# A change to a kernel

A Trainium2 kernel in raw Bass. Each change is traced through the code before it is run; then its result is given, and at the end why.

## The inputs

From the reference program:

~~~python
D_MODEL = 2048
BATCH = 1
SEQ = 256
DEPTH = 1
PLE_DIM = 256
EPS = 1e-6
GM_CHUNK = 128
GM_GROUP_DIM = 128
GM_GROUPS = D_MODEL // 256
GM_WIDTH = GM_GROUPS * GM_GROUP_DIM
DN_HEAD_DIM = 128
DN_HEADS = D_MODEL // DN_HEAD_DIM
DN_WIDTH = DN_HEADS * DN_HEAD_DIM
DN_CONV = 4
DN_CHUNK = 64
D_FF = ((-(-(8 * D_MODEL) // 3) + 255) // 256) * 256
IN_SIZES = (2 * GM_WIDTH, 3 * DN_WIDTH, DN_WIDTH, DN_HEADS, DN_HEADS, 2 * D_MODEL)
IN_WIDTH = sum(IN_SIZES)
IN_SPLIT_POINTS = tuple(int(c) for c in np.cumsum(IN_SIZES)[:-1])
kernel_name = "hybrid_gmlp_gated_deltanet_block"
~~~

The reference program's inputs, by name, type and shape:

~~~text
x: float32 [1, 256, 2048]
p: float32 [1, 1, 256, 256]
norm_mix: float32 [1, 2048]
w_in: float32 [1, 2048, 14368]
gm_v_norm: float32 [1, 1024]
gm_w_s: float32 [1, 8, 128, 128]
gm_b_s: float32 [1, 8, 128]
dn_conv_w: float32 [1, 4, 6144]
dn_a_log: float32 [1, 16]
dn_dt_bias: float32 [1, 16]
dn_out_norm: float32 [1, 128]
w_branch_a: float32 [1, 1024, 2048]
w_branch_b: float32 [1, 2048, 2048]
w_out: float32 [1, 2048, 2048]
norm_ffn: float32 [1, 2048]
w_gate_up: float32 [1, 2048, 11264]
w_down: float32 [1, 5632, 2048]
ple_norm: float32 [1, 2048]
w_ple_gate: float32 [1, 2048, 2048]
w_ple_proj: float32 [1, 256, 2048]
norm_final: float32 [2048]
~~~

## The kernel

This version passes the check below. Parts that the changes do not touch are left out, as marked.

~~~python
import numpy as np
import concourse.bass as bass
from concourse import mybir
F32 = mybir.dt.float32
F32R = mybir.dt.float32r
ACT = mybir.ActivationFunctionType
ALU = mybir.AluOpType
ds = bass.ds
P = 128
SEQ = 256
D = 2048
TILES = SEQ // P
KD = D // P
HEADS = 16
GROUP = 4
NGROUPS = HEADS // GROUP
GM = 1024
GMT = GM // P
FF = 5632
KF = FF // P
PLE = 256
COLS = 512
HALF_K = 2
RING = 4
LEAD = 3
EPS = 1e-6
BIG = 1e30
HID = D // P // HALF_K
HGM = GM // P // HALF_K
HFF = KF // HALF_K
NB = D // COLS
FB = FF // COLS
BLK_U, BLK_V, BLK_Q, BLK_K, BLK_DV, BLK_Z, BLK_GA, BLK_GB = 0, 2, 4, 8, 12, 16, 20, 24
C_MIX, C_FFN, C_PLE, C_FIN, C_GMV, C_DNO, C_CONV = 0, 16, 32, 48, 64, 72, 73
NCOL = C_CONV + 4 * 48
PLAN = [("qkv", 4, 3 * HID, (2, 1)), ("uv", 1, 4 * HID, (2, 2)), ("z", 2, 2 * HID, (1, 1)),
# ... lines 37 to 44 left out
TOTAL = _h
def half_of(phase, i, n):
    return H0[phase] + PER[phase] * i + n
def use_of(phase, i, buf, n):
    base, per = U0[phase]
    return base[buf] + per[buf] * i + n
def build(nc, win, wba, wa, wb, wo, wgu, wd, wpg, wpp, xT_d, pT_d, cols_d, hv_d, gmw_d, gmb_d, out_d):
    scratch_m = nc.dram_tensor("inv_in", (8, 4, 32, 32), F32, kind="Internal").ap()
    scratch_x = nc.dram_tensor("inv_out", (8, 4, 8, 4, 32), F32, kind="Internal").ap()
    cursor = [(nc.sbuf_base + 63) // 64 * 64]
    def at(name, shape, dt, offset=None):
        size = int(np.prod(shape[1:])) * 4
        if offset is None:
            offset = cursor[0]
            cursor[0] += (size + 31) // 32 * 32
        return nc.alloc_sbuf_tensor_at(name, shape, dt, offset=offset)
    def sem(name):
        return nc.alloc_semaphore(name)
# ... lines 63 to 70 left out
    def shared(name, shape, dt, kib):
        return at(name, shape, dt, offset=region + int(kib * 1024))
    oT = shared("oT", [P, HEADS, SEQ], F32, 0)
    conv = [shared(f"conv_{c}", [P, GROUP, SEQ], F32, 16 + 4 * n) for n, c in enumerate("qkv")]
    kn = shared("kn", [P, GROUP, SEQ], F32, 32)
# ... lines 76 to 119 left out
    ones = at("ones", [P, P], F32)
    R = at("R", [P, SEQ], F32)
    Rt = at("Rt", [P, SEQ], F32)
    hv = at("hv", [48, 3], F32)
    tok = at("tok", [P, 5, TILES, HEADS], F32)
    selg = at("selg", [48, GROUP], F32)
    length = at("length", [P, 3, 8], F32)
    rcol = at("rcol", [P, TILES], F32)
    vsum = at("vsum", [P, 2, TILES], F32)
    vrms = at("vrms", [P, TILES], F32)
    sqsum = at("sqsum", [P, 2, SEQ], F32)
    t = [at(f"t{n}", [P, GROUP, SEQ], F32) for n in range(3)]
    pre_at = cursor[0]
    pre = at("pre", [P, GROUP, SEQ + 4], F32)
    phi = at("phi", [P, PLE // P, SEQ], F32R, offset=pre_at)
    plo = at("plo", [P, PLE // P, SEQ], F32R, offset=pre_at + 2048)
    acc = [nc.alloc_psum_tensor(f"acc{n}", [P, 2, COLS], F32) for n in range(2)]
    ps = [nc.alloc_psum_tensor(f"ps{n}", [P, 2, COLS], F32) for n in range(2)]
    psf = [x[:].rearrange("p a n -> p (a n)") for x in ps]
    def heads(flat, width):
        return flat.rearrange("p (h n) -> p h n", n=width)
    accv = [heads(a[:].rearrange("p a n -> p (a n)"), SEQ) for a in acc]
    psv = [heads(x, SEQ) for x in psf]
# ... lines 143 to 148 left out
    consts_made, wba_scaled = sem("consts_made"), sem("wba_scaled")
    sq_added, sq_summed, mean_inv, r_done = sem("sq_added"), sem("sq_summed"), sem("mean_inv"), sem("r_done")
    x0_gain, x0_sq, x0_hi, x0_lo = sem("x0_gain"), sem("x0_sq"), sem("x0_hi"), sem("x0_lo")
    ba_out, rcol_out, rcol_done = sem("ba_out"), sem("rcol_out"), sem("rcol_done")
    ba_dve, ba_act, tok_T, tok_done = sem("ba_dve"), sem("ba_act"), sem("tok_T"), sem("tok_done")
    tok_eg = sem("tok_eg")
    pre_done, conv_mac, conv_done, conv_silu = sem("pre_done"), sem("conv_mac"), sem("conv_done"), sem("conv_silu")
    convv_silu = sem("convv_silu")
    qk_sq, sel_done, g_out = sem("qk_sq"), sem("sel_done"), sem("g_out")
    qk_len, qk_mean, k_inv, k_rooted, k_diag_done, k_rows_out = (sem("qk_len"), sem("qk_mean"), sem("k_inv"), sem("k_rooted"),
                                                                 sem("k_diag_done"), sem("k_rows_out"))
    k_normed, diff_done, decay_done, qdec_done = sem("k_normed"), sem("diff_done"), sem("decay_done"), sem("qdec_done")
    gram_m_out, gram_q_out, negm_done, qkT_done = sem("gram_m_out"), sem("gram_q_out"), sem("negm_done"), sem("qkT_done")
    kT_out, vT_out, k_scaled, v_scaled = sem("kT_out"), sem("vT_out"), sem("k_scaled"), sem("v_scaled")
    m_stored, m_in, x_inv, x_stored, invT_placed, inv_zero = (sem("m_stored"), sem("m_in"), sem("x_inv"), sem("x_stored"),
                                                           sem("invT_placed"), sem("inv_zero"))
    g_copied, exp_done = sem("g_copied"), sem("exp_done")
    merge_out, merge_act, merge_dve = sem("merge_out"), sem("merge_act"), sem("merge_dve")
    delta_out, delta_act, delta_dve = sem("delta_out"), sem("delta_act"), sem("delta_dve")
    o_len, o_mean, o_root, o_diag, o_rows, ps_free = (sem("o_len"), sem("o_mean"), sem("o_root"), sem("o_diag"), sem("o_rows"),
# ... lines 169 to 182 left out
    def load_half(sp, src, row, h, n):
        if not (isinstance(h, int) and h < RING):
            sp.wait_ge(lo_done, h - RING + 1)
        sp.dma_start(raw[:, n % RING], src[ds(row, P), :].rearrange("p (k n) -> p k n", k=HALF_K)).then_inc(raw_in[n % RING], 16)
    def split_hi(act, phase, i, n):
        h, s = half_of(phase, i, n + LEAD), (n + LEAD) % RING
        if isinstance(h, int) and h >= TOTAL:
            return
        act.wait_ge(raw_in[s], i * (16 * PER[phase] // RING) + 16 * (H0[phase] // RING + (n + LEAD) // RING + 1))
        if not (isinstance(h, int) and h < RING):
            act.wait_ge(half_used, h - RING + 1)
        nc.scalar.activation(whi[:, s], raw[:, s], ACT.Copy).then_inc(hi_done, 1)
    def split_lo(dve, phase, i, n):
        h, s = half_of(phase, i, n + LEAD), (n + LEAD) % RING
        if isinstance(h, int) and h >= TOTAL:
            return
        dve.wait_ge(hi_done, h + 1)
        nc.vector.tensor_tensor(wlo[:, s], raw[:, s], whi[:, s].bitcast(F32), ALU.subtract).then_inc(lo_done, 1)
# ... lines 201 to 221 left out
    def acc_free(pe, phase, i, buf, n):
        u = use_of(phase, i, buf, n)
        if not (isinstance(u, int) and u == 0):
            pe.wait_ge(acc_read[buf], u)
    def acc_full(eng, phase, i, end):
        eng.wait_ge(half_used, half_of(phase, i, end))
    def carry_wait(eng):
        eng.sem_inc(waits_carried, 1)
    def bc(ap, n):
        return ap.unsqueeze(2).to_broadcast([ap.shape[0], ap.shape[1], n])
    def over(r, n):
        return r.unsqueeze(1).to_broadcast([r.shape[0], n, r.shape[1]])
    def piece(ap, j):
        return ap[:, 2 * j:2 * j + 2]
    def tiles(ap, blk, j):
        return ap[:, ds(4 * blk + 2 * j, 2)]
    with nc.Block() as block:
# ... lines 239 to 246 left out
            def w_in_block(phase, i, blk, n0, skip=0):
                for n in range(skip, HID):
                    load_half(sp, win, (blk * HID + n) * P, half_of(phase, i, n0 + n), n0 + n)
# ... lines 250 to 293 left out
        def _(pool):
            g = nc.gpsimd
            def chain(ins, value):
                ins.then_inc(pool_step, 1)
                pool.wait_ge(pool_step, value)
            g.memset(ones[:], 1.0).then_inc(consts_made, 1)
            chain(g.memset(ident[:], 0.0), 1)
            g.affine_select(out=ident[:], in_=ident[:], compare_op=ALU.not_equal, fill=1.0, base=0,
                            pattern=[[-1, P]], channel_multiplier=1).then_inc(consts_made, 1)
            chain(g.memset(mask_m[:], 0.0), 2)
            g.affine_select(out=mask_m[:], in_=mask_m[:], compare_op=ALU.is_gt, fill=BIG, base=0,
                            pattern=[[-1, P]], channel_multiplier=1).then_inc(consts_made, 1)
            chain(g.memset(mask_q[:], 0.0), 3)
            g.affine_select(out=mask_q[:], in_=mask_q[:], compare_op=ALU.is_ge, fill=-BIG, base=0,
                            pattern=[[1, P]], channel_multiplier=-1).then_inc(consts_made, 1)
            g.memset(bg[:], 0.0).then_inc(consts_made, 1)
            g.memset(pre[:, :, 0:4], 0.0).then_inc(consts_made, 1)
            chain(g.memset(sqsum[:], 0.0), 4)
            g.memset(inv[:], 0.0)
            g.memset(invT[:], 0.0).then_inc(inv_zero, 1)
            g.memset(blk_eye[:], 0.0).then_inc(eye_made, 1)
            pool.wait_ge(eye_made, 1)
            for q in range(4):
                g.memset(blk_eye[32 * q:32 * q + 32].rearrange("p i c -> p (i c)")[:, 8 * q:256:33], 1.0).then_inc(eye_made, 1)
                pool.wait_ge(eye_made, q + 2)
            for q in range(8):
                pool.wait_ge(x0_sq, q + 1)
                g.tensor_tensor(sqsum[:], sqsum[:], piece(t[1], q % 2), ALU.add).then_inc(sq_added, 1)
                pool.wait_ge(sq_added, q + 1)
            pool.wait_ge(cols_in, 16)
            pool.wait_ge(ba_in, 32)
            g.tensor_tensor(wba_sb[:], wba_sb[:], bc(cols[:, C_MIX:C_MIX + KD], 48), ALU.mult).then_inc(wba_scaled, 1)
            INV_STEPS = 63
# ... lines 327 to 356 left out
            def residual(n):
                s = res[n]
                pool.wait_ge(sq_summed, n + 1)
                g.memset(sqsum[:], 0.0).then_inc(s["added"], 1)
                pool.wait_ge(s["added"], 1)
                with pool.Fori(0, 2) as i:
                    for q in range(4):
                        pool.wait_ge(s["sq"], 4 * i + q + 1)
                        g.tensor_tensor(sqsum[:], sqsum[:], piece(t[1], q % 2), ALU.add).then_inc(s["added"], 1)
                        pool.wait_ge(s["added"], 4 * i + q + 2)
            residual(0)
# ... lines 368 to 374 left out
            for b in range(NB):
# ... lines 376 to 381 left out
                for j in range(2):
                    q = 2 * b + j
                    pool.wait_ge(ple_sq, q + 1)
                    if b < NB - 1:
                        g.tensor_tensor(sqsum[:], sqsum[:], piece(t[1], j), ALU.add).then_inc(sq_added, 1)
                    g.tensor_tensor(tiles(xT, b, j), tiles(xT, b, j),
                                    bc(cols[:, C_FIN + 4 * b + 2 * j:C_FIN + 4 * b + 2 * j + 2], SEQ), ALU.mult).then_inc(ple_gain, 1)
# ... lines 389 to 395 left out
        def _(pe):
            mm = nc.tensor.matmul
            def gemm(phase, i, n0, halves, buf, use, xhi, xlo, rows=False, after=None):
                acc_free(pe, phase, i, buf, use)
                for n in range(halves):
                    use_half(pe, phase, i, n0 + n, buf, n == 0, n == halves - 1, HALF_K * n, xhi, xlo, rows)
                    if after and n in after:
                        after[n]()
            def sum_squares(n):
                for k in range(2):
                    last = mm(psf[0][:, 0:SEQ], ones[:], sqsum[:, k], start=(k == 0), stop=(k == 1))
                last.then_inc(sq_summed, 1)
            def beta_a():
                pe.wait_ge(wba_scaled, 1)
                for k in range(KD):
                    last = mm(psf[1][0:48, 0:SEQ], wba_sb[:, k], xT[:, k], start=(k == 0), stop=(k == KD - 1))
                last.then_inc(ba_out, 1)
                pe.wait_ge(r_done, 1)
                for m in range(TILES):
                    last = mm(psf[0][:, COLS + m:COLS + m + 1], R[0:1, m * P:(m + 1) * P], ones[0:1, 0:1], start=True, stop=True)
                last.then_inc(rcol_out, 1)
            def tok_columns():
                pe.wait_ge(ba_act, 5)
                pe.wait_ge(ba_dve, 7)
                pe.wait_ge(rcol_done, 1)
                for m in range(TILES):
                    last = nc.tensor.transpose(psf[1][:, m * 80:m * 80 + 80], bg[:, m * P:(m + 1) * P], ident[0:80, 0:80])
                last.then_inc(tok_T, 1)
            def first_sum():
                pe.wait_ge(sq_added, 8)
                sum_squares(0)
            pe.wait_ge(consts_made, 6)
            def x_part(c):
                return lambda: pe.wait_ge(x0_lo, c + 1)
            x_part(0)()
            def tok_tile(ap, h, m):
                return ap[:, h, m * P:(m + 1) * P]
            def columns(src, n, signal):
                for h in range(GROUP):
                    for m in range(TILES):
                        c = 8 * n + 2 * h + m
                        last = mm(psf[0][:, c:c + 1], tok_tile(src, h, m), ones[:, 0:1], start=True, stop=True)
                last.then_inc(signal, 1)
            def rows(src, signal):
                for b in range(2):
                    last = mm(ps[0][:, b], ones[:], piece(src, b).rearrange("p h n -> p (h n)"), start=True, stop=True)
                last.then_inc(signal, 1)
            def k_columns(g):
                pe.wait_ge(qk_sq, 2 * g + 1)
                columns(t[1], 1, qk_len)
            def k_rows(g):
                pe.wait_ge(k_diag_done, g + 1)
                rows(t[1], k_rows_out)
            def q_columns(g):
                pe.wait_ge(qk_sq, 2 * g + 2)
                pe.wait_ge(ps_free, g + 1)
                columns(t[0], 0, qk_len)
            def g_rows(g):
                if isinstance(g, int):
                    pe.wait_ge(ps_free, 1)
                else:
                    pe.wait_ge(qkT_done, g)
                pe.wait_ge(sel_done, g + 1)
                for h in range(GROUP):
                    last = mm(psv[1][:, h], selg[32:48, h:h + 1].to_broadcast([16, P]), bg[32:48, :], start=True, stop=True)
                last.then_inc(g_out, 1)
            def gram_m(g):
                if isinstance(g, int):
                    pe.wait_ge(g_copied, 1)
                else:
                    pe.wait_ge(o_gained, g)
                    pe.wait_ge(delta_act, 3 * g)
                pe.wait_ge(k_normed, g + 1)
                for m in range(TILES):
                    for h in range(GROUP):
                        last = mm(psq[1][:, 4 * m + h], tok_tile(kn, h, m), tok_tile(kn, h, m), start=True, stop=True)
                last.then_inc(gram_m_out, 1)
            def transpose_k(g):
                pe.wait_ge(negm_done, g + 1)
                for m in range(TILES):
                    for h in range(GROUP):
                        last = nc.tensor.transpose(psq[1][:, 4 * m + h], tok_tile(kn, h, m), ident[:])
                last.then_inc(kT_out, 1)
            def gram_q(g):
                pe.wait_ge(conv_silu, 2 * g + 2)
                pe.wait_ge(k_scaled, 2 * g + 2)
                for m in range(TILES):
                    for h in range(GROUP):
                        last = mm(psq[1][:, 4 * m + h], tok_tile(kn, h, m), tok_tile(conv[0], h, m), start=True, stop=True)
                last.then_inc(gram_q_out, 1)
            def q_gram_columns(g):
                gram_q(g)
                q_columns(g)
            def last_rows(d):
                return NGROUPS if isinstance(d, int) else d + 2
            def transpose_v(d):
                pe.wait_ge(convv_silu, d + 1)
                pe.wait_ge(qkT_done, d + 1)
                pe.wait_ge(g_copied, last_rows(d))
                for m in range(TILES):
                    for h in range(GROUP):
                        last = nc.tensor.transpose(psq[1][:, 4 * m + h], tok_tile(conv[2], h, m), ident[:])
                last.then_inc(vT_out, 1)
            PAIRS = ((0, 32), (64, 96))
            def merge32_a(d):
                pe.wait_ge(diagT_in, 16 * (d + 1))
                pe.wait_ge(qk_mean, 2 * d + 2)
                carry_wait(pe)
                for a, (top, low) in enumerate(PAIRS):
                    for x in range(8):
                        last = mm(ps[0][top:top + 32, a, 32 * x:32 * x + 32], negm[low:low + 32, x, top:top + 32],
                                  diagT[low:low + 32, x], start=True, stop=True)
                last.then_inc(merge_out, 1)
            def merge32_b(d):
                pe.wait_ge(merge_act, 5 * d + 2)
                pe.wait_ge(diag_turned, d + 1)
                pe.wait_ge(v_scaled, 2 * d + 2)
                carry_wait(pe)
                for a, (top, low) in enumerate(PAIRS):
                    for x in range(8):
                        last = mm(ps[1][top:top + 32, a, 32 * x:32 * x + 32], diag[top:top + 32, x],
                                  p32[top:top + 32, x], start=True, stop=True)
                for x in range(8):
                    last = mm(ps[1][32:64, 0, 256 + 32 * x:288 + 32 * x], p32[0:32, x], diag[0:32, x], start=True, stop=True)
                last.then_inc(merge_out, 1)
            def merge64_a(d):
                pe.wait_ge(invT_placed, 4 * d + 4)
                pe.wait_ge(merge_dve, 4 * d + 2)
                pe.wait_ge(merge_act, 5 * d + 5)
                carry_wait(pe)
                for x in range(8):
                    last = mm(ps[0][0:64, 0, 64 * x:64 * x + 64], negm[64:128, x, 0:64], invT[64:128, x, 64:128], start=True, stop=True)
                last.then_inc(merge_out, 1)
            def merge64_b(d):
                pe.wait_ge(merge_dve, 4 * d + 3)
                carry_wait(pe)
                for x in range(8):
                    last = mm(ps[0][0:64, 1, 64 * x:64 * x + 64], inv[0:64, x, 0:64], p64[:, x], start=True, stop=True)
                last.then_inc(merge_out, 1)
            def first_tile(d):
                pe.wait_ge(merge_dve, 4 * d + 4)
                for h in range(GROUP):
                    last = mm(psq[1][:, h], invT[:, h], vbeta[:, h], start=True, stop=True)
                last.then_inc(delta_out, 1)
                for h in range(GROUP):
                    last = mm(psq[1][:, 4 + h], kbeg[:, h], invT[:, 4 + h], start=True, stop=True)
                last.then_inc(delta_out, 1)
            def carry(d):
                pe.wait_ge(delta_act, 3 * d + 1)
                for h in range(GROUP):
                    last = mm(psq[0][:, h], ktail[:, h], vnew[:, h], start=True, stop=True)
                last.then_inc(delta_out, 1)
            def second_tile(d):
                pe.wait_ge(delta_dve, 2 * d + 2)
                for h in range(GROUP):
                    mm(psq[0][:, 4 + h], invT[:, 4 + h], vbeta[:, 4 + h], start=True, stop=False)
                    last = mm(psq[0][:, 4 + h], nwT[:, h], state[:, h], start=False, stop=True)
                last.then_inc(delta_out, 1)
            def outputs(d):
                pe.wait_ge(delta_act, 3 * d + 2)
                pe.wait_ge(qdec_done, d + 1)
                for h in range(GROUP):
                    mm(psv[1][:, h, 0:P], vnew[:, h], qkT[:, h], start=True, stop=True)
                    mm(psv[1][:, h, P:SEQ], vnew[:, 4 + h], qkT[:, 4 + h], start=True, stop=False)
                    last = mm(psv[1][:, h, P:SEQ], state[:, h], qdec[:, h], start=False, stop=True)
                last.then_inc(delta_out, 1)
            def o_columns(d, g=None):
                pe.wait_ge(delta_act, 3 * d + 3)
                if g is not None:
                    pe.wait_ge(k_normed, g + 1)
                columns(t[2], 2, o_len)
            def o_row(d):
                pe.wait_ge(o_diag, d + 1)
                rows(t[2], o_rows)
            FINISH = {3: transpose_v, 5: merge32_a, 6: merge32_b, 7: merge64_a, 8: merge64_b, 9: first_tile, 10: carry,
                      11: second_tile, 12: outputs}
            FIRST = {15: g_rows, 16: gram_m, 18: transpose_k, 22: q_gram_columns}
            START = {1: g_rows, 14: gram_m, 18: transpose_k, 22: q_gram_columns}
            def stages(d, g, n0):
                steps = {}
                def put(n, f, *a):
                    if n0 <= n < n0 + HID:
                        steps.setdefault(n - n0, []).append(lambda: f(*a))
                if d is not None:
                    for n, f in FINISH.items():
                        put(n, f, d)
                    put(13, o_columns, d, g)
                    put(14, o_row, d)
                if g is not None:
                    put(11, k_columns, g)
                    put(12, k_rows, g)
                    for n, f in (FIRST if isinstance(g, int) else START).items():
                        put(n, f, g)
                return steps
            def group(g, d, extra=({}, {}), last=({}, {})):
                for p, buf, use in ((0, 0, 0), (1, 1, 0), (2, 0, 1)):
                    after = {n: (lambda fs: lambda: [f() for f in fs])(fs) for n, fs in stages(d, g, p * HID).items()}
                    if p < 2:
                        after.update(extra[p])
                        for n, f in last[p].items():
                            after[n] = (lambda a, b: lambda: (a(), b()))(after[n], f) if n in after else f
                    gemm("qkv", g, p * HID, HID, buf, use, ahi, alo, after=after)
# ... lines 598 to 601 left out
            def spatial():
                pe.wait_ge(v_normed, TILES)
                pe.wait_ge(gm_masked, 1)
                pe.wait_ge(ps_free, NGROUPS + 1)
                for x in range(GMT):
                    for m in range(TILES):
                        last = mm(psv[x // 4][:, x % 4, m * P:(m + 1) * P], vg[:, m, x * P:(x + 1) * P], gmw[:, x], start=True, stop=True)
                last.then_inc(sv_out, 1)
# ... lines 610 to 624 left out
            def operand_ready(done, last):
                return lambda: pe.wait_ge(done, last)
# ... lines 627 to 632 left out
            def next_sum(n):
                def f():
                    pe.wait_ge(res[n]["added"], 9)
                    sum_squares(n + 1)
                return f
# ... lines 638 to 666 left out
        def _(act):
            f = nc.scalar.activation
            def split(phase, i, a, b):
                for n in range(a, b):
                    split_hi(act, phase, i, n)
            def root(n):
                act.wait_ge(mean_inv, 2 * n + 2)
                f(R[:], Rt[:], ACT.Sqrt).then_inc(r_done, 1)
            def x_hi(c):
                act.wait_ge(x0_gain, c + 1)
                f(ahi[:, 4 * c:4 * c + 4], t[2 * (c % 2)][:], ACT.Copy).then_inc(x0_hi, 1)
            def x_square(q):
                act.wait_ge(x_in[q // 2], 16)
                if q >= 2:
                    act.wait_ge(sq_added, q - 1)
                f(piece(t[1], q % 2), xT[:, 2 * q:2 * q + 2], ACT.Square).then_inc(x0_sq, 1)
# ... lines 683 to 689 left out
            def silu_qk(c, p, g):
                act.wait_ge(conv_done, 12 * g + 4 * (p + 1))
                f(conv[c][:], conv[c][:], ACT.Silu).then_inc(conv_silu, 1)
                act.wait_ge(conv_silu, 2 * g + p + 1)
                f(t[c][:], conv[c][:], ACT.Square).then_inc(qk_sq, 1)
            def silu_k(g):
                silu_qk(1, 0, g)
            def silu_q(g):
                silu_qk(0, 1, g)
            def k_root(d):
                act.wait_ge(k_inv, d + 1)
                f(length[:, 1], length[:, 1], ACT.Sqrt).then_inc(k_rooted, 1)
            def g_exp(d):
                act.wait_ge(g_copied, d + 1)
                f(vnew[:, 4:8], gb[:, :, P:SEQ], ACT.Exp).then_inc(exp_done, 1)
            def g_copy(d):
                act.wait_ge(g_out, d + 1)
                f(gb[:], psv[1], ACT.Copy).then_inc(g_copied, 1)
            def decay_m(d):
                act.wait_ge(diff_done, 2 * d + 1)
                f(negm[:], negm[:], ACT.Exp, scale=-1.0).then_inc(decay_done, 1)
            def decay_q(d):
                act.wait_ge(diff_done, 2 * d + 2)
                f(qkT[:], qkT[:], ACT.Exp).then_inc(decay_done, 1)
            def silu_v(d):
                act.wait_ge(conv_done, 12 * d + 12)
                f(conv[2][:], conv[2][:], ACT.Silu).then_inc(convv_silu, 1)
            def copy_p32(d):
                act.wait_ge(merge_out, 4 * d + 1)
                for a, top in enumerate((0, 64)):
                    f(p32[top:top + 32], heads(ps[0][top:top + 32, a, 0:256], 32), ACT.Copy).then_inc(merge_act, 1)
                act.wait_ge(diag_turned, d + 1)
                for a in range(2):
                    part = slice(32 * a, 32 * a + 32)
                    f(inv[part, :, part], diag[part], ACT.Copy).then_inc(merge_act, 1)
            def copy_inv(d):
                act.wait_ge(merge_out, 4 * d + 2)
                f(inv[32:64, :, 0:32], heads(ps[1][32:64, 0, 256:512], 32), ACT.Copy).then_inc(merge_act, 1)
            def copy_v0(d):
                act.wait_ge(delta_out, 5 * d + 1)
                f(vnew[:, 0:4], psq[1][:, 0:4], ACT.Copy).then_inc(delta_act, 1)
            def copy_v1(d):
                act.wait_ge(delta_out, 5 * d + 4)
                f(vnew[:, 4:8], psq[0][:, 4:8], ACT.Copy).then_inc(delta_act, 1)
            def square_o(d):
                act.wait_ge(delta_out, 5 * d + 5)
                f(t[2][:], psv[1], ACT.Square).then_inc(delta_act, 1)
            def o_rt(d):
                act.wait_ge(o_mean, 2 * d + 2)
                f(length[:, 2], length[:, 2], ACT.Sqrt).then_inc(o_root, 1)
            def store_m(g):
                act.wait_ge(negm_done, g + 1)
                carry_wait(act)
                for a in range(4):
                    act.dma_start(scratch_m[:, a].rearrange("x i j -> i x j"),
                                  negm[32 * a:32 * a + 32, :, 32 * a:32 * a + 32]).then_inc(m_stored, 16)
            def load_m(g):
                act.wait_ge(m_stored, 64 * (g + 1))
                carry_wait(act)
                for q in range(4):
                    act.dma_start(blk_m[32 * q:32 * q + 32].rearrange("p i j -> p (i j)"),
                                  scratch_m.rearrange("x a i j -> (x a) (i j)")).then_inc(m_in, 16)
            def store_x(d):
                act.wait_ge(x_inv, d + 1)
                carry_wait(act)
                for q in range(4):
                    act.dma_start(scratch_x[:, :, :, q].rearrange("x a c i -> (x a) c i"),
                                  blk_xT[32 * q:32 * q + 32]).then_inc(x_stored, 16)
            def load_diag(d):
                act.wait_ge(x_stored, 64 * (d + 1))
                carry_wait(act)
                act.dma_start(diagT[:], scratch_x.rearrange("x a c q i -> (a c q) x i")).then_inc(diagT_in, 16)
            FINISH = {2: (silu_v,), 3: (store_x,), 4: (load_diag,), 6: (copy_p32,), 7: (copy_inv,), 10: (copy_v0,), 12: (copy_v1,),
                      13: (square_o,), 14: (o_rt,)}
            FIRST = {10: (silu_k,), 12: (k_root,), 15: (g_copy,), 16: (decay_m,), 17: (store_m, g_exp, decay_q), 18: (load_m,), 21: (silu_q,)}
            START = {2: (g_copy,), 10: (silu_k,), 11: (decay_m,), 12: (k_root,), 15: (store_m,), 16: (load_m, g_exp, decay_q), 21: (silu_q,)}
            def beta_g():
                act.wait_ge(ba_dve, 1)
                f(bg[0:16, :], g1[0:16, :], ACT.Sigmoid).then_inc(ba_act, 1)
                f(hv[32:48, 2:3], hv[32:48, 1:2], ACT.Exp).then_inc(ba_act, 1)
                act.wait_ge(ba_dve, 3)
                f(g2[32:48, :], g2[32:48, :], ACT.Exp, scale=-1.0).then_inc(ba_act, 1)
                act.wait_ge(ba_act, 3)
                f(g2[32:48, :], g2[32:48, :], ACT.Ln, bias=1.0).then_inc(ba_act, 1)
            def tails():
                act.wait_ge(ba_dve, 7)
                f(bg[64:80, 0:P], bg[32:48, 0:P], ACT.Exp, bias=bg[32:48, P - 1:P], scale=-1.0).then_inc(ba_act, 1)
            def tok_exp():
                act.wait_ge(tok_done, 2)
                f(tok[:, 3], tok[:, 1], ACT.Exp).then_inc(tok_eg, 1)
            for n in range(3 * HID):
                split_hi(act, "qkv", 0, n)
# ... lines 782 to 817 left out
            def u_block(b):
                act.wait_ge(ps_free, NGROUPS + 1)
                for j in range(2):
                    act.wait_ge(u_scaled, 2 * b + j + 1)
                    f(uT[:, 4 * b + 2 * j:4 * b + 2 * j + 2], piece(t[0], j), ACT.Gelu).then_inc(u_gelu, 1)
            for n in range(4 * HID):
# ... lines 824 to 828 left out
                if n == 18:
                    act.wait_ge(v_mean, 3)
                    f(vrms[:], vrms[:], ACT.Sqrt).then_inc(v_root, 1)
                if n in (23, 31):
                    u_block(n // 8 - 2)
# ... lines 834 to 871 left out
            def ffn(i, first=False):
                if first:
                    split("ffn", i, 0, 5)
                    root(1)
                split("ffn", i, 5 if first else 0, HID)
                for j in range(2):
                    act.wait_ge(ff_scaled, 2 * i + j + 1)
                    f(piece(t[0], j), piece(t[0], j), ACT.Silu).then_inc(ff_silu, 1)
                split("ffn", i, HID, 2 * HID)
                for j in range(2):
                    act.wait_ge(ff_prod, 2 * i + j + 1)
                    f(tiles(fhi, i, j), piece(t[2], j), ACT.Copy).then_inc(ff_hi, 1)
# ... lines 884 to 907 left out
        def _(dve):
            v = nc.vector
            def split(phase, i, a, b):
                for n in range(a, b):
                    split_lo(dve, phase, i, n)
            def mean(n):
                dve.wait_ge(sq_summed, n + 1)
                v.tensor_scalar(Rt[:], psf[0][:, 0:SEQ], 1.0 / D, EPS, ALU.mult, ALU.add).then_inc(mean_inv, 1)
                dve.wait_ge(mean_inv, 2 * n + 1)
                v.reciprocal(Rt[:], Rt[:]).then_inc(mean_inv, 1)
            def x_gain(c):
                dve.wait_ge(x_in[c], 16)
                if c >= 2:
                    dve.wait_ge(x0_lo, c - 1)
                v.tensor_tensor(t[2 * (c % 2)][:], xT[:, 4 * c:4 * c + 4], bc(cols[:, C_MIX + 4 * c:C_MIX + 4 * c + 4], SEQ),
                                ALU.mult).then_inc(x0_gain, 1)
            def x_lo(c):
                dve.wait_ge(x0_hi, c + 1)
                v.tensor_tensor(alo[:, 4 * c:4 * c + 4], t[2 * (c % 2)][:], ahi[:, 4 * c:4 * c + 4].bitcast(F32),
                                ALU.subtract).then_inc(x0_lo, 1)
# ... lines 928 to 935 left out
            def evac(p, g):
                acc_full(dve, "qkv", g, (p + 1) * HID)
                if not (isinstance(g, int) and g == 0 and p == 0):
                    dve.wait_ge(conv_done, 12 * g + 4 * p)
                buf = p % 2
                v.tensor_tensor(pre[:, :, 4:], accv[buf], over(R[:], 4), ALU.mult).then_inc(pre_done, 1)
                dve.wait_ge(pre_done, 3 * g + p + 1)
                dve.sem_inc(acc_read[buf], 1)
            def convolve(c, p, g, pair):
                for tap in range(4):
                    for n in range(2):
                        h = 2 * pair + n
                        y = conv[c][:, h]
                        w = cols[:, ds(C_CONV + tap * 48 + c * HEADS + GROUP * g + h, 1)]
                        src = pre[:, h, 1 + tap:1 + tap + SEQ]
                        if tap == 0:
                            ins = v.tensor_scalar(y, src, w, None, ALU.mult)
                        else:
                            dve.wait_ge(conv_mac, 36 * g + 12 * p + 6 * pair + 2 * (tap - 1) + n + 1)
                            ins = v.scalar_tensor_tensor(y, src, w, y, ALU.mult, ALU.add)
                        ins.then_inc(conv_done if tap == 3 else conv_mac, 1)
            def conv_a(c, p):
                return lambda g: convolve(c, p, g, 0)
            def conv_b(c, p):
                return lambda g: convolve(c, p, g, 1)
            def k_mean(g):
                dve.wait_ge(qk_len, 2 * g + 1)
                x = length[:, 1]
                v.tensor_scalar(x, psf[0][:, 8:16], EPS, None, ALU.add).then_inc(qk_mean, 1)
                dve.wait_ge(qk_mean, 2 * g + 1)
                v.reciprocal(x, x).then_inc(k_inv, 1)
            def q_mean(g):
                dve.wait_ge(qk_len, 2 * g + 2)
                v.tensor_scalar(length[:, 0], psf[0][:, 0:8], EPS, P * EPS, ALU.add, ALU.mult).then_inc(qk_mean, 1)
            def diagonal(c, signal):
                v.tensor_tensor(t[c][:].rearrange("p h (m n) -> p (h m) n", n=P), over(ident[:], 8), bc(length[:, c], P),
                                ALU.mult).then_inc(signal, 1)
            def k_diag(g):
                dve.wait_ge(k_rooted, g + 1)
                diagonal(1, k_diag_done)
            def norm_k(g):
                dve.wait_ge(k_rows_out, g + 1)
                v.tensor_tensor(kn[:], psv[0], conv[1][:], ALU.mult).then_inc(k_normed, 1)
            def decay_q(g):
                dve.wait_ge(conv_silu, 2 * g + 2)
                dve.wait_ge(exp_done, g + 1)
                v.tensor_tensor(qdec[:], conv[0][:, :, P:SEQ], vnew[:, 4:8, :], ALU.mult).then_inc(qdec_done, 1)
            def token(k, m, h, d):
                return tok[:, k, m, ds(GROUP * d + h, 1)]
            def tokens(k, m, d):
                return bc(tok[:, k, m, ds(GROUP * d, GROUP)], P)
            def diff_m(d):
                dve.wait_ge(g_copied, d + 1)
                for m in range(TILES):
                    for h in range(GROUP):
                        x = v.scalar_tensor_tensor(negm[:, 4 * m + h], gb[:, h, m * P:(m + 1) * P], token(1, m, h, d), mask_m[:],
                                                   ALU.subtract, ALU.max)
                x.then_inc(diff_done, 1)
            def diff_q(d):
                for m in range(TILES):
                    for h in range(GROUP):
                        x = v.scalar_tensor_tensor(qkT[:, 4 * m + h], gb[:, h, m * P:(m + 1) * P], token(1, m, h, d), mask_q[:],
                                                   ALU.subtract, ALU.min)
                x.then_inc(diff_done, 1)
            def make_negm(d):
                dve.wait_ge(gram_m_out, d + 1)
                dve.wait_ge(decay_done, 2 * d + 1)
                for m in range(TILES):
                    for h in range(GROUP):
                        x = v.scalar_tensor_tensor(negm[:, 4 * m + h], psq[1][:, 4 * m + h], token(4, m, h, d), negm[:, 4 * m + h],
                                                   ALU.mult, ALU.mult)
                x.then_inc(negm_done, 1)
            def scale_v(d):
                dve.wait_ge(vT_out, d + 1)
                for m in range(TILES):
                    v.tensor_tensor(vbeta[:, 4 * m:4 * m + 4], psq[1][:, 4 * m:4 * m + 4], tokens(0, m, d), ALU.mult).then_inc(v_scaled, 1)
            def scale_k(d):
                dve.wait_ge(kT_out, d + 1)
                v.tensor_tensor(ktail[:], psq[1][:, 0:4], tokens(2, 0, d), ALU.mult).then_inc(k_scaled, 1)
                v.tensor_tensor(kbeg[:], psq[1][:, 4:8], tokens(3, 1, d), ALU.mult).then_inc(k_scaled, 1)
            def make_qkT(d):
                dve.wait_ge(gram_q_out, d + 1)
                dve.wait_ge(decay_done, 2 * d + 2)
                v.tensor_tensor(qkT[:], psq[1], qkT[:], ALU.mult).then_inc(qkT_done, 1)
            def turn_diag(d):
                dve.wait_ge(diagT_in, 16 * (d + 1))
                v.transpose(diag[:].rearrange("p x i -> p (x i)"), diagT[:].rearrange("p x i -> p (x i)")).then_inc(diag_turned, 1)
            def copy_invT32(d):
                dve.wait_ge(merge_out, 4 * d + 2)
                for a, (top, low) in enumerate(((0, 32), (64, 96))):
                    v.tensor_copy(invT[top:top + 32, :, low:low + 32], heads(ps[1][top:top + 32, a, 0:256], 32)).then_inc(merge_dve, 1)
            def copy_p64(d):
                dve.wait_ge(merge_out, 4 * d + 3)
                v.tensor_copy(p64[:], heads(ps[0][0:64, 0], 64)).then_inc(merge_dve, 1)
            def copy_invT64(d):
                dve.wait_ge(merge_out, 4 * d + 4)
                v.tensor_copy(invT[0:64, :, 64:128], heads(ps[0][0:64, 1], 64)).then_inc(merge_dve, 1)
            def copy_nwT(d):
                dve.wait_ge(delta_out, 5 * d + 2)
                v.tensor_scalar(nwT[:], psq[1][:, 4:8], -1.0, None, ALU.mult).then_inc(delta_dve, 1)
            def copy_state(d):
                dve.wait_ge(delta_out, 5 * d + 3)
                v.tensor_copy(state[:], psq[0][:, 0:4]).then_inc(delta_dve, 1)
            def o_inv(d):
                dve.wait_ge(o_len, d + 1)
                v.scalar_tensor_tensor(length[:, 2], psf[0][:, 16:24], 1.0 / P, length[:, 0], ALU.mult, ALU.add).then_inc(o_mean, 1)
                dve.wait_ge(o_mean, 2 * d + 1)
                v.reciprocal(length[:, 2], length[:, 2]).then_inc(o_mean, 1)
            def o_gain(d):
                dve.wait_ge(delta_act, 3 * d + 3)
                v.tensor_scalar(oT[:, ds(GROUP * d, GROUP)], psv[1], cols[:, C_DNO:C_DNO + 1], None, ALU.mult).then_inc(o_gained, 1)
            def o_diagonal(d):
                dve.wait_ge(o_root, d + 1)
                diagonal(2, o_diag)
            def norm_o(d):
                dve.wait_ge(o_gained, d + 1)
                dve.wait_ge(o_rows, d + 1)
                o = oT[:, ds(GROUP * d, GROUP)]
                v.tensor_tensor(o, o, psv[0], ALU.mult).then_inc(ps_free, 1)
            def select_heads(g):
                v.tensor_copy(selg[32:48, :], ident[32:48, ds(32 + GROUP * g, GROUP)]).then_inc(sel_done, 1)
            FINISH = {0: (make_qkT, conv_a(2, 2)), 1: (conv_b(2, 2),), 4: (scale_v,), 5: (turn_diag,), 7: (copy_invT32,), 8: (copy_p64,),
                      9: (copy_invT64,), 10: (copy_nwT,), 11: (copy_state,), 13: (o_gain,), 14: (o_inv, o_diagonal), 15: (norm_o,)}
            FIRST = {11: (select_heads,), 12: (k_mean, k_diag), 13: (norm_k,), 16: (diff_m, make_negm), 17: (diff_q,),
                     18: (conv_a(0, 1),), 19: (conv_b(0, 1),), 20: (scale_k,), 21: (decay_q,), 23: (q_mean,)}
            START = {0: (select_heads,), 10: (diff_m,), 12: (k_mean, k_diag), 13: (norm_k,), 15: (make_negm,), 16: (diff_q,),
                     18: (conv_a(0, 1),), 19: (conv_b(0, 1),), 20: (scale_k,), 21: (decay_q,), 23: (q_mean,)}
            CONV_K = {8: conv_a(1, 0), 9: conv_b(1, 0)}
            def steps(n, d, g):
                if g is not None:
                    for stage in (FIRST if isinstance(g, int) else START).get(n, ()):
                        stage(g)
                if d is not None:
                    for stage in FINISH.get(n, ()):
                        stage(d)
                if g is not None and n in CONV_K:
                    CONV_K[n](g)
            def beta_a():
                dve.wait_ge(ba_out, 1)
                v.tensor_tensor(g1[:], psf[1][0:48, 0:SEQ], R[0:48, :], ALU.mult).then_inc(ba_dve, 1)
                dve.wait_ge(ba_dve, 1)
                v.tensor_scalar(g1[32:48, :], g1[32:48, :], hv[32:48, 0:1], None, ALU.add).then_inc(ba_dve, 1)
                dve.wait_ge(ba_dve, 2)
                v.scalar_tensor_tensor(g2[32:48, :], g1[32:48, :], -1.0, g1[32:48, :], ALU.mult, ALU.max).then_inc(ba_dve, 1)
                dve.wait_ge(rcol_out, 1)
                v.tensor_copy(rcol[:], psf[0][:, COLS:COLS + TILES]).then_inc(rcol_done, 1)
            def sum_g():
                dve.wait_ge(ba_act, 4)
                v.scalar_tensor_tensor(g1[32:48, :], g1[32:48, :], 0.0, g2[32:48, :], ALU.max, ALU.add).then_inc(ba_dve, 1)
                dve.wait_ge(ba_dve, 4)
                v.tensor_scalar(g2[32:48, :], g1[32:48, :], hv[32:48, 2:3], -1.0, ALU.mult, ALU.mult).then_inc(ba_dve, 1)
                dve.wait_ge(ba_dve, 5)
                for m in range(TILES):
                    v.tensor_tensor_scan(bg[32:48, m * P:(m + 1) * P], ones[32:48, :], g2[32:48, m * P:(m + 1) * P], 0.0,
                                         ALU.mult, ALU.add).then_inc(ba_dve, 1)
            def tok_copy():
                dve.wait_ge(tok_T, 1)
                src = psf[1][:, 0:160].rearrange("p (m c) -> p m c", m=TILES)
                for k in (1, 0, 2):
                    v.tensor_copy(tok[:, k], src[:, :, 32 * k:32 * k + 16]).then_inc(tok_done, 1)
                dve.wait_ge(tok_done, 3)
                v.tensor_scalar(tok[:, 4], tok[:, 0], -1.0, None, ALU.mult).then_inc(tok_done, 1)
                dve.wait_ge(tok_eg, 1)
                v.tensor_tensor(tok[:, 3], tok[:, 3], tok[:, 0], ALU.mult).then_inc(tok_done, 1)
                dve.wait_ge(tok_done, 5)
                dve.sem_inc(ps_free, 1)
# ... lines 1102 to 1120 left out
            def v_norm():
                dve.wait_ge(v_gelu, 8)
                v.tensor_tensor(vrms[:], vsum[:, 0], vsum[:, 1], ALU.add).then_inc(v_mean, 1)
                dve.wait_ge(v_mean, 1)
                v.tensor_scalar(vrms[:], vrms[:], 1.0 / GM, EPS, ALU.mult, ALU.add).then_inc(v_mean, 1)
                dve.wait_ge(v_mean, 2)
                v.reciprocal(vrms[:], vrms[:]).then_inc(v_mean, 1)
            def v_scale():
                dve.wait_ge(v_root, 1)
                for m in range(TILES):
                    v.tensor_scalar(vg[:, m], vg[:, m], vrms[:, m:m + 1], None, ALU.mult).then_inc(v_normed, 1)
            def u_block(b):
                acc_full(dve, "uv", 0, (b + 3) * HID)
                for j in range(2):
                    if b:
                        dve.wait_ge(u_gelu, j + 1)
                    v.tensor_tensor(piece(t[0], j), piece(accv[b], j), over(R[:], 2), ALU.mult).then_inc(u_scaled, 1)
                dve.wait_ge(u_scaled, 2 * b + 2)
                dve.sem_inc(acc_read[b], 1)
            def sv_bias():
                dve.wait_ge(sv_out, 1)
                for x in range(GMT):
                    ins = v.scalar_tensor_tensor(ytmp[:, x].rearrange("p (m t) -> p m t", m=TILES),
                                                 psv[x // 4][:, x % 4].rearrange("p (m t) -> p m t", m=TILES), cols[:, C_GMV + x:C_GMV + x + 1],
                                                 over(gmb[:, x], TILES), ALU.mult, ALU.add)
                ins.then_inc(sv_biased, 1)
# ... lines 1147 to 1167 left out
            def times_row(phase, i, end, buf, dst, signal, value):
                acc_full(dve, phase, i, end)
                for j in range(2):
                    x = v.tensor_tensor(piece(dst, j), piece(accv[buf], j), over(R[:], 2), ALU.mult)
                    x.then_inc(signal, 1)
                dve.wait_ge(signal, value + 2)
                dve.sem_inc(acc_read[buf], 1)
            def take_lo(hi, lo, src, blk, done, signal, value):
                for j in range(2):
                    dve.wait_ge(done, value + j + 1)
                    v.tensor_tensor(tiles(lo, blk, j), piece(src, j), tiles(hi, blk, j).bitcast(F32), ALU.subtract).then_inc(signal, 1)
# ... lines 1179 to 1266 left out
def halves(w):
    k, n = w.shape
    x = w.reshape(k // (HALF_K * P), HALF_K, P, n // COLS, COLS).transpose(3, 0, 2, 1, 4)
    return np.ascontiguousarray(x.reshape(-1, HALF_K * COLS))
def features(a, n):
    return np.ascontiguousarray(a.reshape(SEQ, n, P).transpose(2, 1, 0))
def kernel(**inputs):
# ... lines 1274 to 1281 left out
    def per_feature(x):
        return x.reshape(-1, P).T
# ... lines 1284 to 1300 left out
    args = [nc.dram_tensor(f"in_{k}", x.shape, mybir.dt.from_np(x.dtype), kind="ExternalInput").ap() for k, x in arrays.items()]
    out = nc.dram_tensor("out_T", (P, KD, SEQ), F32, kind="ExternalOutput").ap()
# ... lines 1303 to 1307 left out
~~~

## The check

Each version is built for the chip and then run in the instruction-level simulator with its race detector on. The run must end, and the outputs must be finite and agree with the reference within bounds. A version can fail by a data race, a semaphore race, a deadlock, NaN or inf, wrong values, a read of memory that it has not written, or a refusal by the build. The simulator fills memory that was never written with NaN and refuses most reads of bytes that still belong to an earlier tile.

## Change 1, to the kernel above

~~~diff
--- before.py
+++ after.py
@@ -126,6 +126,7 @@
     length = at("length", [P, 3, 8], F32)
     rcol = at("rcol", [P, TILES], F32)
     vsum = at("vsum", [P, 2, TILES], F32)
+    epsc = at("epsc", [P, 1], F32)
     vrms = at("vrms", [P, TILES], F32)
     sqsum = at("sqsum", [P, 2, SEQ], F32)
     t = [at(f"t{n}", [P, GROUP, SEQ], F32) for n in range(3)]
@@ -155,8 +156,8 @@
     pre_done, conv_mac, conv_done, conv_silu = sem("pre_done"), sem("conv_mac"), sem("conv_done"), sem("conv_silu")
     convv_silu = sem("convv_silu")
     qk_sq, sel_done, g_out = sem("qk_sq"), sem("sel_done"), sem("g_out")
-    qk_len, qk_mean, k_inv, k_rooted, k_diag_done, k_rows_out = (sem("qk_len"), sem("qk_mean"), sem("k_inv"), sem("k_rooted"),
-                                                                 sem("k_diag_done"), sem("k_rows_out"))
+    qk_len, qk_mean, eps_made, k_logged, k_rooted, k_rows_out = (sem("qk_len"), sem("qk_mean"), sem("eps_made"), sem("k_logged"),
+                                                                 sem("k_rooted"), sem("k_rows_out"))
     k_normed, diff_done, decay_done, qdec_done = sem("k_normed"), sem("diff_done"), sem("decay_done"), sem("qdec_done")
     gram_m_out, gram_q_out, negm_done, qkT_done = sem("gram_m_out"), sem("gram_q_out"), sem("negm_done"), sem("qkT_done")
     kT_out, vT_out, k_scaled, v_scaled = sem("kT_out"), sem("vT_out"), sem("k_scaled"), sem("v_scaled")
@@ -307,6 +308,7 @@
             g.affine_select(out=mask_q[:], in_=mask_q[:], compare_op=ALU.is_ge, fill=-BIG, base=0,
                             pattern=[[1, P]], channel_multiplier=-1).then_inc(consts_made, 1)
             g.memset(bg[:], 0.0).then_inc(consts_made, 1)
+            g.memset(epsc[:], EPS).then_inc(eps_made, 1)
             g.memset(pre[:, :, 0:4], 0.0).then_inc(consts_made, 1)
             chain(g.memset(sqsum[:], 0.0), 4)
             g.memset(inv[:], 0.0)
@@ -440,11 +442,8 @@
                 for b in range(2):
                     last = mm(ps[0][:, b], ones[:], piece(src, b).rearrange("p h n -> p (h n)"), start=True, stop=True)
                 last.then_inc(signal, 1)
-            def k_columns(g):
+            def k_rows(g):
                 pe.wait_ge(qk_sq, 2 * g + 1)
-                columns(t[1], 1, qk_len)
-            def k_rows(g):
-                pe.wait_ge(k_diag_done, g + 1)
                 rows(t[1], k_rows_out)
             def q_columns(g):
                 pe.wait_ge(qk_sq, 2 * g + 2)
@@ -499,7 +498,7 @@
             PAIRS = ((0, 32), (64, 96))
             def merge32_a(d):
                 pe.wait_ge(diagT_in, 16 * (d + 1))
-                pe.wait_ge(qk_mean, 2 * d + 2)
+                pe.wait_ge(qk_mean, d + 1)
                 carry_wait(pe)
                 for a, (top, low) in enumerate(PAIRS):
                     for x in range(8):
@@ -562,7 +561,7 @@
             def o_columns(d, g=None):
                 pe.wait_ge(delta_act, 3 * d + 3)
                 if g is not None:
-                    pe.wait_ge(k_normed, g + 1)
+                    pe.wait_ge(k_logged, g + 1)
                 columns(t[2], 2, o_len)
             def o_row(d):
                 pe.wait_ge(o_diag, d + 1)
@@ -582,8 +581,7 @@
                     put(13, o_columns, d, g)
                     put(14, o_row, d)
                 if g is not None:
-                    put(11, k_columns, g)
-                    put(12, k_rows, g)
+                    put(11, k_rows, g)
                     for n, f in (FIRST if isinstance(g, int) else START).items():
                         put(n, f, g)
                 return steps
@@ -697,8 +695,10 @@
             def silu_q(g):
                 silu_qk(0, 1, g)
             def k_root(d):
-                act.wait_ge(k_inv, d + 1)
-                f(length[:, 1], length[:, 1], ACT.Sqrt).then_inc(k_rooted, 1)
+                act.wait_ge(k_rows_out, d + 1)
+                f(t[1][:], psv[0], ACT.Ln, bias=epsc[:, 0:1]).then_inc(k_logged, 1)
+                act.wait_ge(k_logged, d + 1)
+                f(t[1][:], t[1][:], ACT.Exp, scale=-0.5).then_inc(k_rooted, 1)
             def g_exp(d):
                 act.wait_ge(g_copied, d + 1)
                 f(vnew[:, 4:8], gb[:, :, P:SEQ], ACT.Exp).then_inc(exp_done, 1)
@@ -761,6 +761,7 @@
                 act.dma_start(diagT[:], scratch_x.rearrange("x a c q i -> (a c q) x i")).then_inc(diagT_in, 16)
             FINISH = {2: (silu_v,), 3: (store_x,), 4: (load_diag,), 6: (copy_p32,), 7: (copy_inv,), 10: (copy_v0,), 12: (copy_v1,),
                       13: (square_o,), 14: (o_rt,)}
+            act.wait_ge(eps_made, 1)
             FIRST = {10: (silu_k,), 12: (k_root,), 15: (g_copy,), 16: (decay_m,), 17: (store_m, g_exp, decay_q), 18: (load_m,), 21: (silu_q,)}
             START = {2: (g_copy,), 10: (silu_k,), 11: (decay_m,), 12: (k_root,), 15: (store_m,), 16: (load_m, g_exp, decay_q), 21: (silu_q,)}
             def beta_g():
@@ -958,24 +959,15 @@
                 return lambda g: convolve(c, p, g, 0)
             def conv_b(c, p):
                 return lambda g: convolve(c, p, g, 1)
-            def k_mean(g):
-                dve.wait_ge(qk_len, 2 * g + 1)
-                x = length[:, 1]
-                v.tensor_scalar(x, psf[0][:, 8:16], EPS, None, ALU.add).then_inc(qk_mean, 1)
-                dve.wait_ge(qk_mean, 2 * g + 1)
-                v.reciprocal(x, x).then_inc(k_inv, 1)
             def q_mean(g):
-                dve.wait_ge(qk_len, 2 * g + 2)
+                dve.wait_ge(qk_len, g + 1)
                 v.tensor_scalar(length[:, 0], psf[0][:, 0:8], EPS, P * EPS, ALU.add, ALU.mult).then_inc(qk_mean, 1)
             def diagonal(c, signal):
                 v.tensor_tensor(t[c][:].rearrange("p h (m n) -> p (h m) n", n=P), over(ident[:], 8), bc(length[:, c], P),
                                 ALU.mult).then_inc(signal, 1)
-            def k_diag(g):
+            def norm_k(g):
                 dve.wait_ge(k_rooted, g + 1)
-                diagonal(1, k_diag_done)
-            def norm_k(g):
-                dve.wait_ge(k_rows_out, g + 1)
-                v.tensor_tensor(kn[:], psv[0], conv[1][:], ALU.mult).then_inc(k_normed, 1)
+                v.tensor_tensor(kn[:], t[1][:], conv[1][:], ALU.mult).then_inc(k_normed, 1)
             def decay_q(g):
                 dve.wait_ge(conv_silu, 2 * g + 2)
                 dve.wait_ge(exp_done, g + 1)
@@ -1056,9 +1048,9 @@
                 v.tensor_copy(selg[32:48, :], ident[32:48, ds(32 + GROUP * g, GROUP)]).then_inc(sel_done, 1)
             FINISH = {0: (make_qkT, conv_a(2, 2)), 1: (conv_b(2, 2),), 4: (scale_v,), 5: (turn_diag,), 7: (copy_invT32,), 8: (copy_p64,),
                       9: (copy_invT64,), 10: (copy_nwT,), 11: (copy_state,), 13: (o_gain,), 14: (o_inv, o_diagonal), 15: (norm_o,)}
-            FIRST = {11: (select_heads,), 12: (k_mean, k_diag), 13: (norm_k,), 16: (diff_m, make_negm), 17: (diff_q,),
+            FIRST = {11: (select_heads,), 13: (norm_k,), 16: (diff_m, make_negm), 17: (diff_q,),
                      18: (conv_a(0, 1),), 19: (conv_b(0, 1),), 20: (scale_k,), 21: (decay_q,), 23: (q_mean,)}
-            START = {0: (select_heads,), 10: (diff_m,), 12: (k_mean, k_diag), 13: (norm_k,), 15: (make_negm,), 16: (diff_q,),
+            START = {0: (select_heads,), 10: (diff_m,), 13: (norm_k,), 15: (make_negm,), 16: (diff_q,),
                      18: (conv_a(0, 1),), 19: (conv_b(0, 1),), 20: (scale_k,), 21: (decay_q,), 23: (q_mean,)}
             CONV_K = {8: conv_a(1, 0), 9: conv_b(1, 0)}
             def steps(n, d, g):
~~~

### Trace

1. The diff, hunk by hunk.
   - SBUF: `epsc` [P,1] is added before `vrms`.
   - Semaphores: `k_inv` and `k_diag_done` go. `eps_made` and `k_logged` come.
   - Pool: a memset of `epsc` increments `eps_made`.
   - PE: `k_columns` goes. `k_rows` now waits `qk_sq` 2g+1 and multiplies the squares in `t[1]` by `ones` into both halves of `ps[0]`.
   - PE: `merge32_a` waits `qk_mean` d+1. `o_columns` waits `k_logged` g+1 instead of `k_normed`.
   - PE: `k_rows` moves from step 12 to step 11.
   - ACT: `k_root` becomes Ln from `psv[0]` to `t[1]`, then Exp with scale -0.5 in place. ACT waits `eps_made` once.
   - DVE: `k_mean` and `k_diag` go. `q_mean` waits `qk_len` g+1. `norm_k` reads `t[1]` after `k_rooted`. The FIRST and START tables lose step 12.

2. Arithmetic. `rows` uses the 128x128 `ones` as the stationary operand, so each partition receives the sum over all 128 features of the squares. Each half has 2 heads x 256 = 512 fp32, exactly one bank. Exp(-0.5 * Ln(s + EPS)) is 1/sqrt(s + EPS), the value that reciprocal, Sqrt and diagonal rows gave before. `norm_k` multiplies it by `conv[1]`, with `t[1]` and `conv[1]` both [P,4,256]. The formula holds.

3. New operand `epsc`. Pool writes it before `eps_made` reaches 1, and `act.wait_ge(eps_made, 1)` stands in the ACT body before any `k_root` is issued. It is a [P,1] fp32 SBUF bias, which ScalarE accepts as a per-partition pointer. The memset depends on nothing, and Pool waits on neither of these new signals. The growth is one 32-byte slot, too small to need a sum. That access is closed.

4. Counts. `qk_len` is now incremented only by `q_columns`, once a group: 1, 2, 3, 4 for g = 0..3, matching `qk_len, g + 1`. `qk_mean` is incremented only by `q_mean`, so d+1 in `merge32_a` matches: 1 for d=0, 4 for d=3. `k_logged` and `k_rooted` each rise by one a group, matching `k_logged, d + 1` and `k_rooted, g + 1`. No printed wait on `k_inv` or `k_diag_done` remains.

5. Is `t[1]` safe in place? Ln overwrites the squares only after `k_rows_out`, carried by the last of the PE products; matmuls complete in program order by the Trainium skill's TensorE page. Exp waits for Ln's `k_logged`. `norm_k` waits for Exp's `k_rooted`. The next group's Square into `t[1]` waits `conv_done` 12g+4, raised by DVE convolutions queued after `norm_k` of the previous group on a strict FIFO engine, with many waits on DVE results between. This chain closes.

6. Can the new waits form a cycle? PE step 11 produces `k_rows_out`, ACT step 12 consumes it and produces `k_logged`, and PE step 13 consumes that in `o_columns`. `k_rows` needs `qk_sq`, from ACT step 10, which needs DVE steps 8 and 9. Each wait points to an earlier step, so this part advances. After Ln, `o_columns` may overwrite columns 16..23 of bank 0, since the only remaining reader of the k sums has finished.

7. Does the earlier `k_rows` find both banks of `ps[0]` free? Take a middle trip, g=1 with d=0. `stages` puts the FINISH entries first, so PE step 11 runs `second_tile(0)` and then `k_rows(1)`.
   - `carry(0)` at step 10 writes `psq[0][:, h]` for h=0..3. These are four 128-wide slots, bank 0 of `ps[0]`. `copy_state` reads them and raises `delta_dve` to 2.
   - `second_tile(0)` waits `delta_dve` 2d+2 = 2, so bank 0 is free. It writes `psq[0][:, 4 + h]`, columns 512..1023, bank 1, and raises `delta_out` to 4.
   - `psq` is defined in a left-out line; its eight slots `4 * m + h` of width P, and its use as a view of the whole of `ps` in `make_qkT`, fix this layout.

8. Bank 1 still holds the second tile's new values. Their only reader is ACT at step 12, `copy_v1`: `act.wait_ge(delta_out, 5 * d + 4)` and then `f(vnew[:, 4:8], psq[0][:, 4:8], ACT.Copy)`, raising `delta_act` to 3d+2 = 2. `k_rows(1)` waits only `qk_sq` 2g+1 = 3, raised by `silu_k` at ACT step 10, before `copy_v1`. It then writes `ps[0][:, 1]`, the same columns 512..1023. The PE does not wait for `delta_act` 2 until `outputs(0)` at step 12, after `k_rows` has been issued.

9. Did the old code close this? Its step 11 product, `columns(t[1], 1, qk_len)`, wrote only columns 8..15 of bank 0, already released by `copy_state`. Its `k_rows` came at step 12 after `outputs(d)`, whose `pe.wait_ge(delta_act, 3 * d + 2)` orders the bank 1 write after `copy_v1`. The move to step 11 passes ahead of that line, and no other wait replaces it.

10. What does the ACT order within step 12 do? The ACT dispatch loop is left out. If `copy_v1` is issued first, its PSUM read and the PE write of `k_rows` are both released when `second_tile` ends: an unordered access and the bank conflict that the Trainium skill's PSUM page describes. If `k_root` is issued first, it waits for `k_rows_out`, so `copy_v1` then reads sums of squares in place of values, finite but wrong. Neither order saves the data.

11. Remaining places. For g=0 with d=None the hazard is absent, as no `second_tile` runs. Trips g=2 and g=3 repeat it, with `delta_out` 9 and 14. The final d=3 has no k stage if g is None there. `o_row` at step 14 follows `o_columns`, hence Ln. `merge32_a` follows `q_mean`, so the q columns in bank 0 are read by then.

12. Weighing. The counts, the formula and `epsc` hold. The fault is certain wherever a group finishes while the next begins: `k_rows` writes bank 1 of `ps[0]` with no printed wait on `copy_v1`. The forecast is a data race between the PE write and the ACT read; consistently wrong values are the second possibility, if ACT places `k_root` first.

Verdict before the run: it fails with a data race (chance of passing: 4 in 100).

### Result

The version failed with a data race.

~~~text
PsumBankConflict: PSUM bank conflict (core 0): Activation READ(ps0) and the earlier PE WRITE(ps0) both use PSUM bank 5, partitions 0-31, and nothing orders them: the earlier instruction is PE instruction #1014 and engine Activation is only synchronized with PE instructions through #1012.
Prior Instruction I-3916 :  PE Matmult out=[dt.float32@ps0_set+512:[[1024, 128], [1, 512]]] in=[dt.float32@t1_117_set+512:[[1024, 128], [1, 512]], dt.float32@ones_104_set:[[128, 128], [1, 128]]] start_tensor_calc=True stop_tensor_calc=True tile_size=(128, 128) tile_position=(0, 0)  update:S[k_rows_out]++1
Current Instruction I-11405 : ACT Activation wait:S[delta_out]>=R[Activation_tmp_11402] out=[dt.float32@vnew_75_set+512:[[1024, 128], [1, 512]]] in=[dt.float32@ps0_set+512:[[1024, 128], [1, 512]], 0, 1, 0] func=ActivationFunctionType.Copy  update:S[delta_act]++1
~~~

## Trying a fix

Steps 8 and 9 found it: PE #1014 is the `b=1` product of `rows`, writing `ps0` from column 512 at step 11, and the Activation reader with `S[delta_out]` is `copy_v1`. The repair tried here puts `k_rows` behind the `delta_act` wait in `outputs`; restoring its step-12 place does so.

~~~diff
--- before.py
+++ after.py
@@ -582,5 +582,5 @@
                     put(14, o_row, d)
                 if g is not None:
-                    put(11, k_rows, g)
+                    put(12, k_rows, g)
                     for n, f in (FIRST if isinstance(g, int) else START).items():
                         put(n, f, g)
~~~

`stages` puts `outputs` before `k_rows`, so its wait for `3 * d + 2` covers both banks. The new risk is a deadlock if ACT issues `k_root` before `copy_v1`. ACT being synchronized only through #1012, short of the two row products, indicates that `copy_v1` comes first. Then `k_root` gets its rows and `o_columns` its `k_logged`. No count or space changes; a left-out dispatch line or a hidden second fault remains the main doubt. Chance of passing: 90 in 100.

The patched version passed the check.

The pass confirms that this placement closes the reported access and that nothing deadlocks under the check; the patched version was not run on a chip. It cures the fault by the `delta_act` wait already in `outputs`, so no wait is added. That wait is not the only possible repair: a wait for the same count of `delta_act` in front of `k_rows` at step 11 would also order the write after `copy_v1`. It gives up only the earlier slot of `k_rows`; the Ln and Exp path and the removal of `k_columns` stay. The printed lines show no second place to mend.

## Why change 1 failed

The deciding rule is that two engines on one PSUM bank and quadrant need an order between them. It is in the message and on the Trainium skill's PSUM page. Before the change, the wait in `outputs` protected the write by `k_rows`, and the narrow product at step 11 stayed out of the second bank. A chip would be harmed: the values can be overwritten before `copy_v1` reads them, and an overlap in time raises `PSUM_COLLISION`.

The trace in hindsight. The deciding steps 8 and 9 hold. Step 7 inferred the layout of `psq`, whose definition is left out, from its printed uses, and the message's offset agrees with it.

Step 10 left the ACT order open. The message settles it for the reported pair: a `k_root` issued first would have waited on `k_rows_out` and synchronized ACT through that write. So `copy_v1` was issued before `k_root`, and the wrong-values branch falls away for that pair. The patched version rests on the same order, since with `k_root` first it would deadlock, and its run ended.

Step 5 closed the reuse of `t[1]` loosely; the chain `k_normed`, `gram_m_out`, `make_negm` orders it.

To carry over. When a PSUM write is moved earlier on the PE queue, or a narrow write there is replaced by one covering both banks, list the last access by another engine to every bank and quadrant it covers. Check that a PE wait on that access's signal, or on a later signal that depends on it, still comes before the write.
